# A change to a kernel

A Trainium2 kernel in raw Bass. Each change is traced through the code before it is run; then its result is given, and at the end why.

## The inputs

From the reference program:

~~~python
D_MODEL = 1024
BATCH = 1
SEQ = 512
DEPTH = 2
N_MEM = 256
N_MIXERS = 2
N_GLA = (DEPTH + 1) // 2
N_CONV = DEPTH // 2
GLA_HEADS = 4
GLA_DK = 128
GLA_DV = 256
GLA_QK = GLA_HEADS * GLA_DK
GLA_V = GLA_HEADS * GLA_DV
GLA_GATE_RANK = 16
GLA_GATE_NORM = 16.0
GLA_CHUNK = 64
CONV_CH = D_MODEL
CONV_WIDTH = 31
MEM_HEADS = 4
MEM_DH = 128
MEM_W = MEM_HEADS * MEM_DH
D_FF = 2816
ALPHA = (2 * DEPTH) ** 0.25
BETA = (8 * DEPTH) ** -0.25
LN_EPS = 1e-5
RMS_EPS = 1e-6
GLA_IN = 2 * GLA_QK + 2 * GLA_V + GLA_GATE_RANK + MEM_W
GLA_OUT_IN = GLA_V + MEM_W
CONV_IN = 2 * CONV_CH + MEM_W
CONV_OUT_IN = CONV_CH + MEM_W
kernel_name = "hybrid_gla_conformer_deepnorm_memory"
_drawn_inputs = setup_inputs
def setup_inputs(seed: int = 0) -> dict:
    key = jax.random.key(seed)
    ks = jax.random.split(key, 20)
    nrm = lambda k, shape, s: jax.random.normal(k, shape, jnp.float32) * s
    return {
        "x": nrm(ks[0], (BATCH, SEQ, D_MODEL), 1.0),
        "mem": nrm(ks[1], (BATCH, N_MEM, D_MODEL), 1.0),
        "ln_g": 1.0 + nrm(ks[2], (DEPTH, 3, D_MODEL), 0.01),
        "ln_b": nrm(ks[3], (DEPTH, 3, D_MODEL), 0.01),
        "ffn1_w_gu": nrm(ks[4], (DEPTH, D_MODEL, 2 * D_FF), D_MODEL ** -0.5),
        "ffn1_w_down": nrm(ks[5], (DEPTH, D_FF, D_MODEL), BETA * D_FF ** -0.5),
        "ffn2_w_gu": nrm(ks[6], (DEPTH, D_MODEL, 2 * D_FF), D_MODEL ** -0.5),
        "ffn2_w_down": nrm(ks[7], (DEPTH, D_FF, D_MODEL), BETA * D_FF ** -0.5),
        "mem_w_kv": nrm(ks[8], (DEPTH, D_MODEL, 2 * MEM_W), D_MODEL ** -0.5),
        "gla_w_in": nrm(ks[9], (N_GLA, D_MODEL, GLA_IN), D_MODEL ** -0.5),
        "gla_w_gate2": nrm(ks[10], (N_GLA, GLA_GATE_RANK, GLA_QK), GLA_GATE_RANK ** -0.5),
        "gla_b_gate": nrm(ks[11], (N_GLA, GLA_QK), 0.01),
        "gla_g_onorm": 1.0 + nrm(ks[12], (N_GLA, GLA_DV), 0.01),
        "gla_w_out": nrm(ks[13], (N_GLA, GLA_OUT_IN, D_MODEL), BETA * GLA_OUT_IN ** -0.5),
        "conv_w_in": nrm(ks[14], (N_CONV, D_MODEL, CONV_IN), D_MODEL ** -0.5),
        "conv_w_dw": nrm(ks[15], (N_CONV, CONV_WIDTH, CONV_CH), CONV_WIDTH ** -0.5),
        "conv_b_dw": nrm(ks[16], (N_CONV, CONV_CH), 0.01),
        "conv_ln_g": 1.0 + nrm(ks[17], (N_CONV, CONV_CH), 0.01),
        "conv_ln_b": nrm(ks[18], (N_CONV, CONV_CH), 0.01),
        "conv_w_out": nrm(ks[19], (N_CONV, CONV_OUT_IN, D_MODEL), BETA * CONV_OUT_IN ** -0.5),
    }
def setup_inputs(seed=0):
    import zlib
    import numpy as np
    out = dict(_drawn_inputs(seed))
    spreads = {}
    factors = {'gla_w_gate2': 3.108,
     'gla_b_gate': 24.252,
     'gla_g_onorm': 55.629,
     'conv_b_dw': 8.0,
     'conv_ln_g': 53.668,
     'conv_ln_b': 54.165,
     'mem': 3.328,
     'mem_w_kv': 3.24}
    for name, (base, spread) in spreads.items():
        noise = np.random.default_rng([zlib.crc32(name.encode()), seed]).standard_normal(out[name].shape)
        drawn = base * np.exp(spread * noise) if base else spread * noise
        out[name] = __import__('jax').numpy.asarray(drawn.astype(out[name].dtype))
    for name, factor in factors.items():
        out[name] = (out[name] * factor).astype(out[name].dtype)
    return out
~~~

## The kernel

This version passes the check below. Parts that the changes do not touch are left out, as marked.

~~~python
from contextlib import ExitStack
import concourse.bass as bass
from concourse import mybir
ALU = mybir.AluOpType
ACT = mybir.ActivationFunctionType
F32 = mybir.dt.float32
F32R = mybir.dt.float32r
I32 = mybir.dt.int32
AX_X = mybir.AxisListType.X
P = 128
SEQ = 512
D = 1024
DK = D // P
# ... lines 14 to 16 left out
FF = 2816
FK = FF // P
# ... lines 19 to 23 left out
WIDTH = 31
# ... lines 25 to 41 left out
N_FFN = FK + 16
FFN_N = [8, 70, 108, 168]
GLA_N, GLA_OUT_N = 46, 62
CONV_N, CONV_OUT_N = 146, 160
DIAG_N = CONV_N + 10
# ... lines 47 to 53 stand in the diff
LN_ROW = {0: 0, 1: 1, 2: 2, 3: 3, 5: 4, 6: 5}
HALVED = [6, 6, 6, 6, DK, 6, 6]
UNIT = [0, 2, 4, 6, 8, 9, 11]
# ... lines 57 to 68 left out
def x_base(ln, h=1):
    return DK * (UNIT[ln] + h + 1)
# ... lines 71 to 73 left out
    return range(TB) if HALVED[ln] == DK else range(2 * h, 2 * h + 2)
RES_BASE = [0, 8, 24, 32, 40, 40, 56]
RES_PER = {0: 1, 1: 2, 2: 1, 3: 1, 5: 2, 6: 1}
# ... lines 77 to 82 stand in the diff
        def views(*specs):
            got = []
            with ExitStack() as part:
                for n, (name, shape, dt) in enumerate(specs):
                    got.append(part.enter_context(nc.sbuf_tensor(name, shape, dt)))
            return got
        def sb(name, shape, dt=F32):
            return ctx.enter_context(nc.sbuf_tensor(name, shape, dt))
        w_tap_hi = sb("w_tap_hi", [P, 2 * WIDTH], F32R)
        w_tap_lo = sb("w_tap_lo", [P, 2 * WIDTH], F32R)
        tiny = sb("tiny", [P, 72])
        prm = sb("prm", [P, ROWS])
        w_dw = sb("w_dw", [P, DK * WIDTH])
# ... lines 96 to 101 left out
        xlo = sb("xlo", [P, DK, SEQ], F32R)
        u = sb("u", [P, DK, SEQ])
        raw = sb("raw", [P, 2, 8, 256])
# ... lines 105 to 110 stand in the diff
        act_out = [scratch[:, 7, :], scratch[:, 8, :]]
        diag_rstd = rstd
        mean_sq, sq_mean, var, rs = tiny[:, 0:8], tiny[:, 8:12], tiny[:, 12:16], tiny[:, 16:20]
        rms_v, rms_r, minus_half = tiny[:, 20:36], tiny[:, 36:52], tiny[:, 52:68]
        row_max, neg_max, row_sum, inv_sum = (small[:, 4 * i:4 * i + 4] for i in range(4))
        xin, mem_in, mem_hi, mem_lo, kv_t, kv_v, rows_in, dw_in = views(
            ("xin", [P, TB, D], F32), ("mem_in", [P, MB, D], F32),
            ("mem_hi", [P, DK, NMEM], F32R), ("mem_lo", [P, DK, NMEM], F32R),
            ("kv_t", [P, DEPTH, 8, NMEM], F32), ("kv_v", [P, DEPTH, MB, 512], F32),
            ("rows_in", [ROWS, P], F32), ("dw_in", [WIDTH, D], F32))
# ... lines 121 to 152 left out
        rows_loaded, mem_loaded, x_loaded, consts, gate_w_loaded = (
            sem(n) for n in ("rows_loaded", "mem_loaded", "x_loaded", "consts", "gate_w_loaded"))
        raw_loaded = [sem("raw_loaded0"), sem("raw_loaded1")]
        hi_ready, lo_ready, w_used = sem("hi_ready"), sem("lo_ready"), sem("w_used")
        tr_done, tr_evac = sem("tr_done"), sem("tr_evac")
        mem_hi_ready, mem_ready = sem("mem_hi_ready"), sem("mem_ready")
        kv_evac, kvv_done, kvv_evac, kv_stored, kv_loaded = (
            sem(n) for n in ("kv_evac", "kvv_done", "kvv_evac", "kv_stored", "kv_loaded"))
        silu_done, mul_done, h_hi_done, h_done = (
            sem(n) for n in ("silu_done", "mul_done", "h_hi_done", "h_done"))
        y_even, y_evac, res_done, u0_ready, u_acc, q_acc, sq_done = (
            sem(n) for n in ("y_even", "y_evac", "res_done", "u0_ready", "u_acc", "q_acc", "sq_done"))
        shift_mm, shift_ready, stats_mm, stat_step, var_ready, rs_ready, rstd_diag, mean_mm, rstd_mm = (
            sem(n) for n in ("shift_mm", "shift_ready", "stats_mm", "stat_step", "var_ready",
                             "rs_ready", "rstd_diag", "mean_mm", "rstd_mm"))
        y_half, u_half, sq_half, q_half = (sem(n) for n in ("y_half", "u_half", "sq_half", "q_half"))
        centred, normed, affine_done, x_hi_ready, x_ready = (
            sem(n) for n in ("centred", "normed", "affine_done", "x_hi_ready", "x_ready"))
        gla_evac, z_mm, gate_act, gate_chain, vt_mm, v_evac, exps, prods = (
            sem(n) for n in ("gla_evac", "z_mm", "gate_act", "gate_chain", "vt_mm", "v_evac",
                             "exps", "prods"))
        scores_mm, max_done, neg_max_done, p_exp, inv_done, p_norm, pt_mm, pt_evac, mo_mm, mo_hi_done, mo_done = (
            sem(n) for n in ("scores_mm", "max_done", "neg_max_done", "p_exp", "inv_done", "p_norm",
                             "pt_mm", "pt_evac", "mo_mm", "mo_hi_done", "mo_done"))
        kdt_mm, kdt_evac, att_mm, att_evac, ds_mm, state_done, o_mm, o_read, ss_done = (
            sem(n) for n in ("kdt_mm", "kdt_evac", "att_mm", "att_evac", "ds_mm", "state_done",
                             "o_mm", "o_read", "ss_done"))
        reset_done, att_clear = sem("reset_done"), sem("att_clear")
        rms_mm, rms_var, rms_rs, rms_diag, rms_bcast, y_scaled, y_ready, y_hi_done, y_done, gla_masks = (
            sem(n) for n in ("rms_mm", "rms_var", "rms_rs", "rms_diag", "rms_bcast", "y_scaled",
# ... lines 183 to 188 stand in the diff
        fin_mm, fin_act, fin_dve, out_stored = (sem(n) for n in ("fin_mm", "fin_act", "fin_dve", "out_stored"))
        block = ctx.enter_context(nc.Block())
        @block.sync
# ... lines 192 to 198 stand in the diff
            def ffn(f):
                layer, which = divmod(f, 2)
                w_gu = a["ffn1_w_gu" if which == 0 else "ffn2_w_gu"][layer].rearrange("(k p) n -> p k n", p=P)
                w_dn = a["ffn1_w_down" if which == 0 else "ffn2_w_down"][layer].rearrange("(k p) n -> p k n", p=P)
                n0 = FFN_N[f]
                if f == 0:
                    for i in range(FK // 2):
                        load(n0 + 2 * i, 0, cols(w_gu, i * 256))
                        load(n0 + 2 * i + 1, 1, cols(w_gu, i * 256 + FF))
                        if i < 2 * len(TAPS_K):
# ... lines 209 to 223 stand in the diff
                for half, to in enumerate((whi, wlo)):
                    sp.dma_start(to[:, g % 2, 0:kc, :].bitcast(F32), diag_dram[g, half, :, 0:kc, :]).then_inc(diag_loaded[g % 2], 16)
            def out_proj(w, n0, free=None):
                w = w.rearrange("(k p) n -> p k n", p=P)
                wa, wb = w[:, B_K:B_K + A_K, :], w[:, 0:B_K, :]
                load(n0, 0, cols(wa, 0), free)
                load(n0 + 1, 1, cols(wa, 256), free)
                if free is not None:
# ... lines 232 to 239 left out
            def load_parameters():
                r0 = 0
                for name, rows in (("ln_g", DEPTH * 3 * DK), ("ln_b", DEPTH * 3 * DK), ("conv_b_dw", DK),
# ... lines 243 to 246 left out
                    sp.dma_start(rows_in[r0:r0 + rows, :], src).then_inc(rows_loaded, 16)
                    r0 += rows
                sp.dma_start(dw_in[:, :], a["conv_w_dw"][0]).then_inc(rows_loaded, 16)
            sp.dma_start(mem_in[:, :, :], a["mem"][0].rearrange("(b p) d -> p b d", p=P)).then_inc(mem_loaded, 16)
            for layer in range(DEPTH):
                w = a["mem_w_kv"][layer].rearrange("(k p) n -> p k n", p=P)
                for c in range(4):
                    n = KV_N + 4 * layer + c
                    load(n, n % 2, cols(w, c * 256))
                    if n == 1:
                        sp.dma_start(xin[:, :, :], a["x"][0].rearrange("(b p) d -> p b d", p=P)).then_inc(x_loaded, 16)
# ... lines 258 to 263 left out
            load(n + 2, 0, cols(w, 3344, P))
            load(n + 3, 1, cols(w, 3472, P))
            sp.wait_ge(x_ready, x_base(LN_FFN[0]) + DK)
            sp.wait_ge(kv_stored, 64)
            sp.dma_start(kv_of[0], kv_dram[0]).then_inc(kv_loaded, 16)
            with sp.Fori(0, 6) as i:
                load(n + 4 + 2 * i, 0, cols(w, i * 512))
                load(n + 5 + 2 * i, 1, cols(w, i * 512 + 256))
            out_proj(a["gla_w_out"][0], GLA_OUT_N)
            ffn(1)
# ... lines 274 to 290 stand in the diff
            out_proj(a["conv_w_out"][0], CONV_OUT_N, free=DIAG_N)
            ffn(3)
            to = out[0].rearrange("(b p) d -> p b d", p=P)
            for k in range(DK):
                sp.wait_ge(fin_act, k + 1)
                sp.dma_start(to[:, 0:2, k * P:(k + 1) * P], out_tok[:, k, 0:2, :]).then_inc(out_stored, 16)
            for k in range(DK):
                if k < 4:
                    sp.wait_ge(fin_dve, k + 1)
                else:
                    sp.wait_ge(fin_act, DK + k - 3)
                sp.dma_start(to[:, 2:4, k * P:(k + 1) * P], out_tok[:, k, 2:4, :]).then_inc(out_stored, 16)
            sp.wait_ge(out_stored, 16 * 2 * DK)
        @block.gpsimd
        def _(pool):
            def split_lo(n, s, kc=8, width=256, after_dve=False):
                pool.wait_ge(hi_ready, n + 1)
                if after_dve:
                    pool.wait_ge(lo_ready, n)
                nc.gpsimd.tensor_tensor(wlo[:, s, 0:kc, 0:width], raw[:, s, 0:kc, 0:width],
                                        whi[:, s, 0:kc, 0:width].bitcast(F32), ALU.subtract).then_inc(lo_ready, 1)
            def lo_of(base, ks, tok, lo, hi):
                for k in ks:
# ... lines 314 to 316 left out
                    nc.gpsimd.tensor_tensor(lo[:, k, tok], u[:, k, tok], hi[:, k, tok].bitcast(F32),
                                            ALU.subtract).then_inc(x_ready, 1)
# ... lines 319 to 322 left out
            def norm(ln):
# ... lines 324 to 326 left out
                lo_of(x_base(ln, 1), range(DK), tokens(ln, 1), xlo, xhi)
# ... lines 328 to 333 left out
            for k in range(DK):
                pool.wait_ge(mem_hi_ready, 2 * k + 2)
                nc.gpsimd.tensor_tensor(mem_lo[:, k, :], kv_t[:, 0, k, :],
# ... lines 337 to 343 stand in the diff
                g, kc = i // 2, TAPS_K[i // 2]
                if i:
                    pool.wait_ge(diag_stored, 16 * i)
                values = (w_tap_lo if i % 2 else w_tap_hi)[:, :].bitcast(F32).rearrange("p (t j) -> p j t", t=2)
# ... lines 348 to 387 left out
        def _(act):
            def split_hi(turn, s, kc=8, width=256, late=False, used=None):
                n = 2 * turn + s
                if isinstance(n, int) and n >= N_CHUNKS:
                    return
                if not isinstance(n, int) or n >= 2:
                    act.wait_ge(w_used, n - 1 if used is None else used)
                loads = turn + 1 if not isinstance(turn, int) or n < DIAG_N else turn - 1
                if late:
                    loads = turn - 1
                act.wait_ge(raw_loaded[s], 16 * loads)
                nc.scalar.copy(whi[:, s, 0:kc, 0:width], raw[:, s, 0:kc, 0:width]).then_inc(hi_ready, 1)
            def ffn_pair(f, i, nxt):
                t0 = FFN_N[f] // 2
                act.wait_ge(w_used, FFN_N[f] + 2 * i + 1)
                split_hi(t0 + i + 1, 0, 8 if nxt else DOWN_K[0], late=f == 3)
                for t in range(2):
                    if not isinstance(i, int) or f + i > 0:
                        act.wait_ge(h_done, FK * f + 2 * i)
                    nc.scalar.activation(act_out[t], bank[t][:, :], ACT.Silu).then_inc(silu_done, 1)
                act.wait_ge(w_used, FFN_N[f] + 2 * i + 2)
                split_hi(t0 + i + 1, 1, 8 if nxt else DOWN_K[1], late=f == 3)
                if isinstance(i, int) and f + i == 0:
                    act.wait_ge(kv_stored, 64)
# ... lines 412 to 417 stand in the diff
                    if d == 0:
                        act.wait_ge(u0_ready, ln + 1)
                    else:
                        act.wait_ge(y_evac, Y_BASE[ln] + d + 1)
                    if d >= 2:
                        act.wait_ge(q_acc, ACC_BASE[ln] + max(1, d - 2))
                    nc.scalar.activation(sq[t], u[:, d, :], ACT.Square).then_inc(sq_done, 1)
            def half_squares(ln, h, ds):
                tok = tokens(ln, h)
                for d in ds:
# ... lines 428 to 436 left out
            def spare_split_hi(f):
                n = FFN_N[f] + FK + 14
                act.wait_ge(w_used, FFN_N[f] + FK)
                act.wait_ge(raw_loaded[0], 16 * (n // 2 + 1 if f < 3 else n // 2 - 1))
                nc.scalar.copy(spare_hi[:, 0:DOWN_K[2], :], raw[:, 0, 0:DOWN_K[2], :]).then_inc(hi_ready, 1)
# ... lines 442 to 467 left out
            def affine(ln, h, ks, hi, g_row, b_row, func=ACT.Identity):
                tok, done = tokens(ln, h), DK * (UNIT[ln] + h)
                def rounded(k):
                    act.wait_ge(affine_done, done + k + 1)
                    nc.scalar.copy(hi[:, k, tok], u[:, k, tok]).then_inc(x_hi_ready, 1)
# ... lines 473 to 509 left out
            def probs_back(m, h):
# ... lines 511 to 515 left out
                nc.scalar.copy(probs_t[:, 0, :], bank[6][:, :]).then_inc(pt_evac, 1)
                if m == 1:
                    act.wait_ge(pt_mm, 2 * g + 2)
                    nc.scalar.copy(probs_t[:, 1, :], bank[7][:, :]).then_inc(pt_evac, 1)
            def mo_hi_copy(m, h):
                g = HEADS * m + h
                act.wait_ge(mo_mm, g + 1)
                nc.scalar.copy(mo_hi_of[m][:, h, :], bank[7][:, :]).then_inc(mo_hi_done, 1)
            def x_part(k0):
                for k in range(k0, k0 + 4):
                    act.wait_ge(tr_done, 1 + DK + k)
                    nc.scalar.copy(u[:, k, :], bank[4 + k % 4][:, :]).then_inc(tr_evac, 1)
                    act.wait_ge(tr_evac, 1 + k)
                    nc.scalar.copy(xhi[:, k, :], u[:, k, :]).then_inc(x_hi_ready, 1)
            for k in range(DK):
                act.wait_ge(tr_done, 1 + k)
                nc.scalar.copy(kv_t[:, 0, k, :], bank[4 + k % 4][:, 0:NMEM]).then_inc(mem_hi_ready, 1)
                act.wait_ge(mem_hi_ready, 2 * k + 1)
                nc.scalar.copy(mem_hi[:, k, :], kv_t[:, 0, k, :]).then_inc(mem_hi_ready, 1)
                if k % 4 == 3:
                    split_hi(0, k // 4)
            for n in range(8):
                act.wait_ge(w_used, n + 1)
                split_hi(n // 2 + 1, n % 2)
                for t in range(2):
                    if n == 0 and t == 0:
                        act.wait_ge(mem_ready, DK)
                    nc.scalar.copy(kv_t[:, n // 4, 2 * (n % 4) + t, :], bank[2 * (n % 2) + t][:, 0:NMEM]).then_inc(kv_evac, 1)
                if n < 2:
                    x_part(4 * n)
                if n == 2:
                    act.wait_ge(tr_done, 2 * DK + 1)
                    nc.scalar.copy(prm[:, :], bank[4][:, 0:ROWS]).then_inc(tr_evac, 1)
# ... lines 549 to 555 stand in the diff
            act.wait_ge(kvv_evac, 4)
            for layer in range(DEPTH):
                act.dma_start(kv_dram[layer, :, 0:1024],
# ... lines 559 to 564 left out
            def step(j, kc=8, width=256):
                act.wait_ge(w_used, GLA_N + j + 1)
# ... lines 567 to 587 left out
            def to_sbuf(dst, b):
                nc.scalar.copy(dst, bank[b][:, :]).then_inc(gla_evac, 1)
# ... lines 590 to 593 left out
            nc.scalar.copy(a_t, bank[2][0:RANK, :]).then_inc(gla_evac, 1)
# ... lines 595 to 602 left out
            for j in range(8):
                if j < 6:
                    step(4 + j)
                else:
                    act.wait_ge(w_used, GLA_N + 4 + j + 1)
# ... lines 608 to 626 left out
            def kd_evac(h):
                act.wait_ge(kdt_mm, h + 1)
                nc.scalar.copy(bk[:, h, :], bank[4][:, :]).then_inc(kdt_evac, 1)
            kd_evac(0)
            for h in range(HEADS):
                if h + 1 < HEADS:
                    kd_evac(h + 1)
                for e, tmp in ((0, exp_a), (1, exp_b)):
                    b = bank[2 * (h % 2) + e][:, :]
                    act.wait_ge(o_mm, 2 * h + e + 1)
                    nc.scalar.copy(u[:, 2 * h + e, :], b).then_inc(o_read, 1)
# ... lines 638 to 640 left out
            for j in range(4):
# ... lines 642 to 644 left out
                for k in (range(0, 4) if j == 2 else range(4, 8) if j == 3 else ()):
# ... lines 646 to 648 left out
                    nc.scalar.copy(y_hi[:, k, :], u[:, k, :]).then_inc(y_hi_done, 1)
# ... lines 650 to 653 left out
            def conv_step(j, kc=8):
                act.wait_ge(w_used, CONV_N + j + 1)
                split_hi(t0 + (j + 2) // 2, j % 2, kc)
            def a_copies(i):
                for t in range(2):
                    nc.scalar.copy(conv_in[:, 2 * i + t, PAD:PAD + SEQ], bank[t][:, :]).then_inc(conv_evac, 1)
            def sigmoids(i):
                if i:
                    act.wait_ge(glu_done, 2 * i)
                for t in range(2):
                    nc.scalar.activation(act_out[t], bank[2 + t][:, :], ACT.Sigmoid).then_inc(conv_evac, 1)
# ... lines 665 to 682 stand in the diff
                act.wait_ge(glu_done, 4 + t + 1)
# ... lines 684 to 712 stand in the diff
            ffn(3)
            ln = LN_FFN[3]
            def last_affine(h, *ks):
                affine(ln, h, ks, None, ROW_G + LN_ROW[ln] * DK, ROW_B + LN_ROW[ln] * DK)
            def to_tokens(h, ks):
                for k in ks:
                    act.wait_ge(fin_mm, DK * h + k + 1)
                    nc.scalar.copy(out_tok[:, k, 2 * h:2 * h + 2, :],
# ... lines 721 to 729 left out
        def _(dve):
            def split_lo(n, s, kc=8, width=256):
                dve.wait_ge(hi_ready, n + 1)
                if not isinstance(n, int) or n:
                    dve.wait_ge(lo_ready, n)
                nc.vector.tensor_tensor(wlo[:, s, 0:kc, 0:width], raw[:, s, 0:kc, 0:width],
                                        whi[:, s, 0:kc, 0:width].bitcast(F32), ALU.subtract).then_inc(lo_ready, 1)
            def ffn_pair(f, i, nxt=True):
                split_lo(FFN_N[f] + 2 * i + 2, 0, 8 if nxt else DOWN_K[0])
                for t in range(2):
                    dve.wait_ge(w_used, FFN_N[f] + 2 * i + 2)
                    dve.wait_ge(silu_done, FK * f + 2 * i + t + 1)
                    nc.vector.tensor_tensor(act_out[t], act_out[t], bank[2 + t][:, :], ALU.mult).then_inc(mul_done, 1)
                split_lo(FFN_N[f] + 2 * i + 3, 1, 8 if nxt else DOWN_K[1])
                for t in range(2):
                    dve.wait_ge(h_hi_done, FK * f + 2 * i + t + 1)
# ... lines 746 to 751 stand in the diff
                dve.wait_ge(y_evac, Y_BASE[ln] + d + 1)
                if isinstance(d, int) and d == 1:
# ... lines 754 to 758 left out
            def add_square(ln, d, t):
                dve.wait_ge(sq_done, Y_BASE[ln] + d + 1)
                if isinstance(d, int) and d == 1:
# ... lines 762 to 765 left out
            def take_shift(ln):
                dve.wait_ge(y_evac, Y_BASE[ln] + 1)
                dve.wait_ge(shift_ready, ln + 1)
                nc.vector.tensor_tensor(u[:, 0, :], u[:, 0, :], shift, ALU.subtract).then_inc(u0_ready, 1)
            def scaled_x(ln, d):
# ... lines 771 to 774 left out
                else:
                    nc.vector.scalar_tensor_tensor(out=u[:, d, :], in0=src[:, d, :], scalar=ALPHA, in1=shift,
                                                   op0=ALU.mult, op1=ALU.subtract).then_inc(res_done, 1)
# ... lines 778 to 781 left out
            def residual_pair(ln, p, n_used, coef, banks):
                for t in range(2):
# ... lines 784 to 790 left out
                    else:
                        dve.wait_ge(w_used, n_used)
# ... lines 793 to 799 left out
            def half_block(ln, h, d, n_used, coef, banks):
                tok, no = tokens(ln, h), half_no(ln, h, d)
                dve.wait_ge(res_done, RES_BASE[ln] + RES_PER[ln] * (d + 1))
                if h == 1 and d == 7:
                    dve.wait_ge(w_used, n_used)
# ... lines 805 to 822 left out
            def norm_by_halves(ln, n_used, coef, banks, n, width=256):
# ... lines 824 to 836 left out
                if n is not None:
                    split_lo(n + 1, 1, 8, width)
                norm(ln, 1)
            def spare_split_lo(n):
                dve.wait_ge(hi_ready, n + 1)
                dve.wait_ge(lo_ready, n)
                nc.vector.tensor_tensor(spare_lo[:, 0:DOWN_K[2], :], raw[:, 0, 0:DOWN_K[2], :],
                                        spare_hi[:, 0:DOWN_K[2], :].bitcast(F32), ALU.subtract).then_inc(lo_ready, 1)
# ... lines 845 to 850 stand in the diff
                    else:
                        split_lo(n0 + 4 * p + 2, 0, DOWN_K[2])
                    split_lo(n0 + 4 * p + 3, 1, DOWN_K[3])
                    if p < 3:
                        split_lo(n0 + 4 * p + 4, 0, DOWN_K[0])
                        residual_pair(ln, p, n0 + 4 * p + 4, 0.5, DOWN_BANKS[p])
                        split_lo(n0 + 4 * p + 5, 1, DOWN_K[1])
# ... lines 858 to 870 left out
            def norm(ln, h):
# ... lines 872 to 880 left out
                nc.vector.tensor_tensor(var[:, part], mean_sq[:, c0 + nb:c0 + 2 * nb], sq_mean[:, part],
                                        ALU.subtract).then_inc(stat_step, 1)
# ... lines 883 to 906 left out
            def maxima(m, h):
                g = HEADS * m + h
                for j in range(2):
                    dve.wait_ge(scores_mm, 2 * g + j + 1)
                    nc.vector.tensor_reduce(row_max[:, 2 * j:2 * j + 2],
                                            bank[4 + j][:, :].rearrange("p (b m) -> p b m", b=2),
                                            AX_X, ALU.max).then_inc(max_done, 1)
                dve.wait_ge(max_done, 2 * g + 2)
                nc.vector.tensor_scalar(neg_max, row_max, -MEM_SCALE, None, ALU.mult).then_inc(neg_max_done, 1)
            def normalise(m, h):
                g = HEADS * m + h
                probs = pp_of[m][:, 0:1024].rearrange("p (b m) -> p b m", b=TB)
                dve.wait_ge(p_exp, 4 * g + 4)
                nc.vector.reciprocal(inv_sum, row_sum).then_inc(inv_done, 1)
                dve.wait_ge(inv_done, g + 1)
                for b in range(TB):
                    nc.vector.tensor_scalar(probs[:, b, :], probs[:, b, :], inv_sum[:, b:b + 1], None,
                                            ALU.mult).then_inc(p_norm, 1)
# ... lines 925 to 931 left out
            def mo_lo_part(m, h):
                dve.wait_ge(mo_hi_done, HEADS * m + h + 1)
                nc.vector.tensor_tensor(mo_lo_of[m][:, h, :], bank[7][:, :], mo_hi_of[m][:, h, :].bitcast(F32),
                                        ALU.subtract).then_inc(mo_done, 1)
# ... lines 936 to 938 left out
            dve.wait_ge(x_ready, x_base(LN_FFN[0]) + DK)
# ... lines 940 to 942 left out
            def gate(h):
# ... lines 944 to 947 left out
                nc.vector.tensor_tensor(gate_t, gate_t, exp_a, ALU.subtract).then_inc(gate_chain, 1)
                dve.wait_ge(gate_chain, 3 * h + 3)
                nc.vector.tensor_tensor_scan(bk[:, h, :], reset, gate_t, 0.0, ALU.mult, ALU.add).then_inc(gate_chain, 1)
            def decayed(h):
# ... lines 952 to 957 left out
                nc.vector.tensor_tensor(gate_t.rearrange("p (c s) -> p c s", s=CHUNK),
                                        b_h[:, :, CHUNK - 1:CHUNK].to_broadcast([P, NCH, CHUNK]), b_h,
                                        ALU.subtract).then_inc(prods, 1)
# ... lines 961 to 1020 left out
            for h in range(HEADS):
# ... lines 1022 to 1030 left out
                for k in (2 * h, 2 * h + 1):
                    dve.wait_ge(y_hi_done, k + 1)
                    nc.vector.tensor_tensor(y_lo[:, k, :], u[:, k, :], y_hi[:, k, :].bitcast(F32),
# ... lines 1034 to 1039 stand in the diff
                dve.wait_ge(conv_evac, c_evac)
                for t in range(2):
                    nc.vector.tensor_tensor(conv_in[:, 2 * i + t, PAD:PAD + SEQ], conv_in[:, 2 * i + t, PAD:PAD + SEQ],
                                            act_out[t], ALU.mult).then_inc(glu_done, 1)
            def cin_lo_parts():
                for t in range(2):
                    dve.wait_ge(cin_hi_done, t + 1)
# ... lines 1047 to 1058 stand in the diff
                            nc.vector.tensor_scalar(u[:, c, :], src, w, prm[:, ROW_BDW + c:ROW_BDW + c + 1],
                                                    ALU.mult, ALU.add).then_inc(taps_done, 1)
                        else:
                            dve.wait_ge(taps_done, 2 * WIDTH * i + 2 * (j - 1) + t + 1)
                            nc.vector.scalar_tensor_tensor(out=u[:, c, :], in0=src, scalar=w, in1=u[:, c, :],
                                                           op0=ALU.mult, op1=ALU.add).then_inc(taps_done, 1)
                    for step, *which in between.get(j, ()):
                        step(*which)
            def take_out_shift(i):
                for t in range(2):
                    d = 2 * i + t
                    if d == 0:
                        take_shift(LN_CONV)
# ... lines 1072 to 1108 stand in the diff
            residual_out(LN_CONV_OUT, CONV_OUT_N)
            ffn(3)
            for k in range(4):
# ... lines 1112 to 1115 left out
        def _(pe):
            def mm3(to, s, k, t, hi, lo, start, stop):
                w = slice(t * P, t * P + P)
                nc.tensor.matmul(to, whi[:, s, k, w], hi, start=start, stop=False)
                nc.tensor.matmul(to, whi[:, s, k, w], lo, start=False, stop=False)
                return nc.tensor.matmul(to, wlo[:, s, k, w], hi, start=False, stop=stop)
            def mm3_half(h, to, w_hi, w_lo, k, t, hi, lo, k_in, start, stop):
                w, tok = slice(t * P, t * P + P), slice(HALF * h, HALF * h + HALF)
                nc.tensor.matmul(to[:, tok], w_hi[:, k, w], hi[:, k_in, tok], start=start, stop=False, skip_group_check=True)
# ... lines 1125 to 1132 stand in the diff
                    for k in range(DK):
                        for t, b in enumerate(banks):
                            last = mm3(bank[b][:, :], s, k, t, xhi[:, k, :], xlo[:, k, :], k == 0, k == DK - 1)
                last.then_inc(w_used, 1)
            def by_halves(s, banks, hi, lo, ready, start):
                for k in range(DK + 1):
                    if k < DK:
                        pe.wait_ge(x_hi_ready, ready + k + 1)
                        for t, b in enumerate(banks):
                            for half in (whi, wlo):
                                nc.tensor.matmul(bank[b][:, :], half[:, s, k, t * P:t * P + P], hi[:, k, 0:SEQ],
                                                 start=(start and k == 0 and half is whi), stop=False)
                    if k:
                        pe.wait_ge(x_ready, ready + k)
# ... lines 1147 to 1176 left out
            def fed_half(ln, h, s, banks):
                tok, base = tokens(ln, h), x_base(ln, h)
                for k in range(DK + 1):
# ... lines 1180 to 1185 left out
                    if k:
                        pe.wait_ge(x_ready, base + k)
# ... lines 1188 to 1193 left out
            def first_chunks(ln, n, banks0, banks1):
                for h in range(2):
                    pe.wait_ge(lo_ready, n + 1)
                    last = fed_half(ln, h, 0, banks0)
                    if h:
                        last.then_inc(w_used, 1)
                    else:
                        pe.wait_ge(lo_ready, n + 2)
# ... lines 1202 to 1207 left out
                    if h:
                        last.then_inc(w_used, 1)
            def ffn_pair(f, i, between=None):
                n = FFN_N[f] + 2 * i
                if not isinstance(i, int):
                    pe.wait_ge(silu_done, FK * f + 2 * i)
# ... lines 1214 to 1219 left out
                if not isinstance(i, int):
                    pe.wait_ge(mul_done, FK * f + 2 * i)
                chunk(n + 1, 1, (2, 3))
            def down_pair(f, p):
                ln, n = LN_FFN[f], FFN_N[f] + FK + 4 * p
                k0 = 0
                for c, kc in enumerate(DOWN_K):
                    pe.wait_ge(lo_ready, n + c + 1)
                    if p == 0:
                        pe.wait_ge(h_done, FK * f + k0 + kc)
# ... lines 1230 to 1482 left out
            for h in range(HEADS):
# ... lines 1484 to 1489 left out
                for e in range(2):
                    to = bank[2 * (h % 2) + e]
                    if h >= 2:
                        pe.wait_ge(o_read, 4 * (h - 2) + 2 * e + 2)
                    cols = slice(h * 256 + e * P, h * 256 + (e + 1) * P)
# ... lines 1495 to 1532 left out
            def diag_chunk(g):
                pe.wait_ge(diag_loaded[g % 2], 32 * (g // 2 + 1))
                if g == 0:
                    pe.wait_ge(cin_done, 2)
                    pe.wait_ge(conv_evac, 20)
                for j in range(TAPS_K[g]):
                    tap = 8 * g + j
                    for t in range(2):
                        last = mm3(bank[2 + t][:, :], g % 2, j, t, cin_hi[:, t, tap:tap + SEQ], cin_lo[:, t, tap:tap + SEQ],
                                   tap == 0, tap == WIDTH - 1)
                last.then_inc(w_used, 1)
# ... lines 1544 to 1550 stand in the diff
            pe.wait_ge(conv_evac, 9)
            scores(1, 0)
            pe.wait_ge(conv_evac, 10)
            conv_chunk(6)
            transposes(1, 0)
            pe.wait_ge(conv_evac, 12)
# ... lines 1557 to 1563 left out
            pe.wait_ge(conv_evac, 18)
# ... lines 1565 to 1575 left out
            pe.wait_ge(shift_ready, LN_CONV + 1)
            out_a(LN_CONV_OUT, CONV_OUT_N, 0, 1, mo_hi_c, mo_lo_c)
            pe.wait_ge(conv_evac, 22)
# ... lines 1579 to 1625 left out
~~~

## The check

Each version is built for the chip and then run in the instruction-level simulator with its race detector on. The run must end, and the outputs must be finite and agree with the reference within bounds. A version can fail by a data race, a semaphore race, a deadlock, NaN or inf, wrong values, a read of memory that it has not written, or a refusal by the build. The simulator fills memory that was never written with NaN and refuses most reads of bytes that still belong to an earlier tile.

## Change 1, to the kernel above

~~~diff
--- before.py
+++ after.py
@@ -47,7 +47,9 @@
 N_CHUNKS = 206
 DOWN_K = [4, 4, 7, 7]
 A_K, B_K = 4, 8
-PE_C = 6
+PE_C = 4
+EARLY = 10
+CONV_COLS = [0, D, 256, D + 256, 2 * D, 2 * D + 256, 512, 512 + D, 768, 768 + D]
 TAPS_K = [8, 8, 8, 7]
 LN_FFN = [0, 2, 3, 6]
 LN_GLA_OUT, LN_CONV, LN_CONV_OUT = 1, 4, 5
@@ -77,6 +79,7 @@
 def build(nc, a, out):
     kv_dram = nc.dram_tensor("kv_scratch", (DEPTH, P, 2048), F32, kind="Internal").ap()
     diag_dram = nc.dram_tensor("diag_scratch", (len(TAPS_K), 2, P, 8, 2 * P), F32, kind="Internal").ap()
+    lo_dram = nc.dram_tensor("lo_scratch", (EARLY, 2, P, 4, 256), F32, kind="Internal").ap()
     with ExitStack() as ctx:
         def sem(name):
             return ctx.enter_context(nc.semaphore(name))
@@ -105,6 +108,8 @@
         whi = sb("whi", [P, 2, 8, 256], F32R)
         wlo = sb("wlo", [P, 2, 8, 256], F32R)
         diag_tmp, = views(("diag_tmp", [P, 8, 2 * P], F32R))
+        early_raw, early_hi, early_lo = views(
+            ("early_raw", [P, 4, 256], F32), ("early_hi", [P, 4, 256], F32R), ("early_lo", [P, 4, 256], F32R))
         scratch = sb("scratch", [P, 9, SEQ])
         usum, qsum, shift, delta, rstd = (scratch[:, i, :] for i in range(5))
         sq = [scratch[:, 5, :], scratch[:, 6, :]]
@@ -183,6 +188,9 @@
                              "y_ready", "y_hi_done", "y_done", "gla_masks"))
         diag_built, diag_stored = sem("diag_built"), sem("diag_stored")
         diag_loaded = [sem("diag_loaded0"), sem("diag_loaded1")]
+        early_loaded, early_hi_done, early_done, early_stored = (
+            sem(n) for n in ("early_loaded", "early_hi_done", "early_done", "early_stored"))
+        conv_lo_loaded = [sem("conv_lo_loaded0"), sem("conv_lo_loaded1")]
         conv_evac, glu_done, taps_done, conv_pad, tap_split, cin_hi_done, cin_done = (
             sem(n) for n in ("conv_evac", "glu_done", "taps_done", "conv_pad", "tap_split",
                              "cin_hi_done", "cin_done"))
@@ -192,7 +200,10 @@
         def _(sp):
             def load(n, s, src, free=None):
                 if not isinstance(n, int) or n >= 2:
-                    sp.wait_ge(lo_ready, n - 1 if free is None else free)
+                    if free is None:
+                        sp.wait_ge(lo_ready, n - 1)
+                    else:
+                        sp.wait_ge(hi_ready, free)
                 sp.dma_start(raw[:, s, 0:src.shape[1], 0:src.shape[2]], src).then_inc(raw_loaded[s], 16)
             def cols(w, c0, width=256):
                 return w[:, :, bass.ds(c0, width)]
@@ -209,15 +220,40 @@
                             sp.wait_ge(diag_built, i + 1)
                             sp.dma_start(diag_dram[i // 2, i % 2], diag_tmp[:, :, :].bitcast(F32)).then_inc(diag_stored, 16)
                 else:
-                    with sp.Fori(0, FK // 2) as i:
+                    def gate_and_up(i):
                         load(n0 + 2 * i, 0, cols(w_gu, i * 256))
                         load(n0 + 2 * i + 1, 1, cols(w_gu, i * 256 + FF))
+                    def early_load(e):
+                        sp.dma_start(early_raw[:, :, :], cols(w_conv[:, 4 * (f - 1):4 * f, :], e * 256)).then_inc(early_loaded, 16)
+                    def early_store(e):
+                        to = lo_dram[bass.ds(e, 1), f - 1].rearrange("e p k n -> p (e k) n")
+                        sp.dma_start(to, early_lo[:, :, :].bitcast(F32)).then_inc(early_stored, 16)
+                    w_conv = a["conv_w_in"][0].rearrange("(k p) n -> p k n", p=P)
+                    if f < 3:
+                        gate_and_up(0)
+                        gate_and_up(1)
+                        sp.wait_ge(x_ready, x_base((LN_GLA_OUT, LN_FFN[1])[f - 1]) + DK)
+                        early_load(0)
+                        with sp.Fori(2, FK // 2) as i:
+                            gate_and_up(i)
+                            sp.wait_ge(early_done, EARLY * (f - 1) + i)
+                            early_store(i - 2)
+                            early_load(i - 1)
+                    else:
+                        with sp.Fori(0, FK // 2) as i:
+                            gate_and_up(i)
                 n0 += FK
-                with sp.Fori(0, 4) as p:
+                def down(p):
                     k = 0
                     for c, kc in enumerate(DOWN_K):
+                        if isinstance(p, int) and 0 < f < 3 and c == 2:
+                            sp.wait_ge(early_done, EARLY * f + 1)
+                            early_store(EARLY - 1)
                         load(n0 + 4 * p + c, c % 2, cols(w_dn[:, k:k + kc, :], p * 256))
                         k += kc
+                down(0)
+                with sp.Fori(1, 4) as p:
+                    down(p)
             def diagonals(g):
                 kc = TAPS_K[g]
                 sp.wait_ge(w_used, DIAG_N + g - 1)
@@ -274,17 +310,17 @@
             ffn(2)
             w = a["conv_w_in"][0].rearrange("(k p) n -> p k n", p=P)
             n = CONV_N
-            with sp.Fori(0, 2) as i:
-                load(n + 2 * i, 0, cols(w, i * 256))
-                load(n + 2 * i + 1, 1, cols(w, i * 256 + D))
-            load(n + 4, 0, cols(w, 2 * D))
-            load(n + 5, 1, cols(w, 2 * D + 256))
+            for j in range(4):
+                load(n + j, j % 2, cols(w, CONV_COLS[j]))
             sp.wait_ge(x_ready, x_base(LN_FFN[2]) + DK)
             sp.dma_start(kv_of[1], kv_dram[1]).then_inc(kv_loaded, 16)
-            load(n + 6, 0, cols(w, 768))
-            load(n + 7, 1, cols(w, 768 + D))
-            load(n + 8, 0, cols(w, 512))
-            load(n + 9, 1, cols(w, 512 + D))
+            sp.wait_ge(early_stored, 16 * (2 * EARLY + 1))
+            for j in range(2, 10):
+                sp.wait_ge(w_used, n + j - 1)
+                sp.dma_start(wlo[:, j % 2, :, :].rearrange("p (e k) n -> p e k n", e=2).bitcast(F32),
+                             lo_dram[CONV_COLS[j] // 256].rearrange("e p k n -> p e k n")).then_inc(conv_lo_loaded[j % 2], 16)
+                if j < 8:
+                    load(n + j + 2, j % 2, cols(w, CONV_COLS[j + 2]), free=n + j + 1)
             sp.wait_ge(diag_stored, 16 * 2 * len(TAPS_K))
             diagonals(0)
             diagonals(1)
@@ -337,7 +373,7 @@
                                         mem_hi[:, k, :].bitcast(F32), ALU.subtract).then_inc(mem_ready, 1)
             lo_of(0, range(DK), slice(0, SEQ), xlo, xhi)
             pool.wait_ge(tap_split, 1)
-            nc.gpsimd.tensor_tensor(w_tap_lo[:, :], w_dw[:, PE_C * WIDTH:DK * WIDTH], w_tap_hi[:, :].bitcast(F32),
+            nc.gpsimd.tensor_tensor(w_tap_lo[:, :], w_dw[:, PE_C * WIDTH:(PE_C + 2) * WIDTH], w_tap_hi[:, :].bitcast(F32),
                                     ALU.subtract).then_inc(tap_split, 1)
             pool.wait_ge(tap_split, 2)
             for i in range(2 * len(TAPS_K)):
@@ -412,6 +448,9 @@
                 for t in range(2):
                     act.wait_ge(mul_done, FK * f + 2 * i + t + 1)
                     nc.scalar.copy(h_hi[:, bass.ds(2 * i + t, 1), :], act_out[t].rearrange("p (a s) -> p a s", a=1)).then_inc(h_hi_done, 1)
+                if f in (1, 2) and not (isinstance(i, int) and i == 0):
+                    act.wait_ge(early_loaded, 16 * (EARLY * (f - 1) + i))
+                    nc.scalar.copy(early_hi[:, :, :], early_raw[:, :, :]).then_inc(early_hi_done, 1)
             def squares(ln, p):
                 for t in range(2):
                     d = 2 * p + t
@@ -549,7 +588,7 @@
                     act.wait_ge(tr_done, 2 * DK + 2)
                     nc.scalar.copy(w_dw[:, :], bank[5][:, 0:DK * WIDTH]).then_inc(tr_evac, 1)
                     act.wait_ge(tr_evac, DK + 2)
-                    nc.scalar.copy(w_tap_hi[:, :], w_dw[:, PE_C * WIDTH:DK * WIDTH]).then_inc(tap_split, 1)
+                    nc.scalar.copy(w_tap_hi[:, :], w_dw[:, PE_C * WIDTH:(PE_C + 2) * WIDTH]).then_inc(tap_split, 1)
             for j in range(4):
                 act.wait_ge(kvv_done, j + 1)
                 nc.scalar.copy(kv_v[:, j // 2, j % 2, :], bank[4 + j][:, :]).then_inc(kvv_evac, 1)
@@ -665,18 +704,20 @@
             for i in range(2):
                 conv_step(2 * i)
                 a_copies(i)
+                act.wait_ge(w_used, CONV_N + 2 * i + 2)
+                sigmoids(i)
                 conv_step(2 * i + 1)
-                sigmoids(i)
             for c in range(2):
                 conv_step(4 + c)
                 for t in range(2):
                     nc.scalar.copy(qm_c[:, 2 * c + t, :], bank[2 * c + t][:, :]).then_inc(conv_evac, 1)
             exps_of(1, 0)
             conv_step(6)
-            a_copies(3)
+            a_copies(2)
             probs_back(1, 0)
+            act.wait_ge(w_used, CONV_N + 8)
+            sigmoids(2)
             conv_step(7)
-            sigmoids(2)
             mo_hi_copy(1, 0)
             exps_of(1, 1)
             for t in range(2):
@@ -684,29 +725,30 @@
                 nc.scalar.copy(cin_hi[:, t, :], conv_in[:, PE_C + t, :]).then_inc(cin_hi_done, 1)
             act.sem_inc(hi_ready, len(TAPS_K))
             act.wait_ge(w_used, DIAG_N - 1)
-            a_copies(2)
+            a_copies(3)
             probs_back(1, 1)
             act.wait_ge(w_used, DIAG_N)
             sigmoids(3)
             shift_copy(LN_CONV, 0)
             mo_hi_copy(1, 1)
             exps_of(1, 2)
+            squares(LN_CONV, 0)
             probs_back(1, 2)
-            squares(LN_CONV, 0)
+            squares(LN_CONV, 1)
             mo_hi_copy(1, 2)
             exps_of(1, 3)
-            squares(LN_CONV, 1)
             split_hi(CONV_OUT_N // 2, 0, A_K)
             probs_back(1, 3)
-            split_hi(CONV_OUT_N // 2, 1, A_K)
+            act.wait_ge(w_used, DIAG_N + len(TAPS_K))
             for t in range(2):
                 c = PE_C + t
                 nc.scalar.activation(u[:, c, :], bank[2 + t][:, :], ACT.Identity,
                                      bias=prm[:, ROW_BDW + c:ROW_BDW + c + 1]).then_inc(conv_evac, 1)
             mo_hi_copy(1, 3)
+            split_hi(CONV_OUT_N // 2, 1, A_K)
             squares(LN_CONV, 2)
+            squares(LN_CONV, 3)
             split_hi(CONV_OUT_N // 2 + 1, 0, B_K)
-            squares(LN_CONV, 3)
             split_hi(CONV_OUT_N // 2 + 1, 1, B_K)
             affine(LN_CONV, 0, range(DK), c_hi, ROW_CG, ROW_CB, ACT.Silu)
             out_proj(LN_CONV_OUT, CONV_OUT_N)
@@ -746,6 +788,11 @@
                     nc.vector.tensor_tensor(h_lo[:, bass.ds(2 * i + t, 1), :], act_out[t].rearrange("p (a s) -> p a s", a=1),
                                             h_hi[:, bass.ds(2 * i + t, 1), :].bitcast(F32),
                                             ALU.subtract).then_inc(h_done, 1)
+                if f in (1, 2) and not (isinstance(i, int) and i == 0):
+                    dve.wait_ge(early_hi_done, EARLY * (f - 1) + i)
+                    dve.wait_ge(early_stored, 16 * (EARLY * (f - 1) + i))
+                    nc.vector.tensor_tensor(early_lo[:, :, :], early_raw[:, :, :], early_hi[:, :, :].bitcast(F32),
+                                            ALU.subtract).then_inc(early_done, 1)
             def blk(x, d):
                 return x[:, bass.ds(d, 1), :].rearrange("p a s -> p (a s)")
             def add_sum(ln, d):
@@ -845,6 +892,8 @@
             def residual_ffn(f, ln, n0):
                 if f == 0:
                     dve.wait_ge(diag_stored, 16 * 2 * len(TAPS_K))
+                elif f < 3:
+                    dve.wait_ge(early_stored, 16 * (EARLY * f + 1))
                 for p in range(4):
                     if p == 3:
                         spare_split_lo(n0 + 14)
@@ -1034,6 +1083,8 @@
                                             ALU.subtract).then_inc(y_done, 1)
             split_lo(GLA_OUT_N + 2, 0)
             residual_out(LN_GLA_OUT, GLA_OUT_N)
+            dve.sem_inc(early_done, 1)
+            dve.sem_inc(early_stored, 16)
             ffn(1)
             ffn(2)
             def glu(i, c_evac):
@@ -1047,12 +1098,12 @@
                     nc.vector.tensor_tensor(cin_lo[:, t, :], conv_in[:, PE_C + t, :], cin_hi[:, t, :].bitcast(F32),
                                             ALU.subtract).then_inc(cin_done, 1)
             def after_diagonals():
-                dve.sem_inc(lo_ready, len(TAPS_K))
+                dve.sem_inc(lo_ready, 8 + len(TAPS_K))
             def taps(i, between):
                 dve.wait_ge(glu_done, (2, 4, 8)[i])
                 for j in range(WIDTH):
                     for t in range(2):
-                        c = 2 * i + t
+                        c = (0, 2, 6)[i] + t
                         src = conv_in[:, c, j:j + SEQ]
                         w = w_dw[:, c * WIDTH + j:c * WIDTH + j + 1]
                         if j == 0:
@@ -1072,37 +1123,36 @@
                         continue
                     nc.vector.tensor_tensor(u[:, d, :], u[:, d, :], shift, ALU.subtract).then_inc(y_evac, 1)
                     add_sum(LN_CONV, d)
+            def pe_blocks():
+                dve.wait_ge(conv_evac, 22)
+                take_out_shift(2)
             def add_squares(i):
                 if i:
                     add_square(LN_CONV, 2 * i, 0)
                 add_square(LN_CONV, 2 * i + 1, 1)
             dve.wait_ge(x_ready, x_base(LN_FFN[2]) + DK)
             dve.wait_ge(conv_pad, 1)
-            n0 = CONV_N
-            split_lo(n0 + 2, 0)
-            split_lo(n0 + 3, 1)
             glu(0, 4)
-            taps(0, {7: [(split_lo, n0 + 4, 0)], 14: [(split_lo, n0 + 5, 1), (glu, 1, 8)], 20: [(split_lo, n0 + 6, 0)],
-                     25: [(maxima, 1, 0)], 27: [(split_lo, n0 + 7, 1)], 28: [(normalise, 1, 0)]})
+            taps(0, {14: [(glu, 1, 8)], 29: [(maxima, 1, 0)]})
             dve.wait_ge(taps_done, 2 * WIDTH)
             dve.sem_inc(y_evac, 1)
-            taps(1, {5: [(split_lo, n0 + 8, 0)],
-                     14: [(maxima, 1, 1), (mo_lo_part, 1, 0), (split_lo, n0 + 9, 1), (glu, 3, 16), (normalise, 1, 1)],
-                     17: [(cin_lo_parts,), (after_diagonals,)], 27: [(mo_lo_part, 1, 1), (maxima, 1, 2)],
-                     30: [(normalise, 1, 2), (glu, 2, 20)]})
+            taps(1, {2: [(normalise, 1, 0)], 15: [(maxima, 1, 1), (glu, 2, 16), (mo_lo_part, 1, 0)],
+                     18: [(cin_lo_parts,), (after_diagonals,), (normalise, 1, 1)]})
             dve.wait_ge(taps_done, 4 * WIDTH)
+            glu(3, 20)
+            mo_lo_part(1, 1)
+            maxima(1, 2)
             take_out_shift(0)
+            normalise(1, 2)
             take_out_shift(1)
-            taps(2, {6: [(mo_lo_part, 1, 2), (maxima, 1, 3)], 8: [(add_squares, 0)],
-                     10: [(normalise, 1, 3)], 16: [(add_squares, 1)], 19: [(split_lo, CONV_OUT_N, 0, A_K)],
-                     25: [(split_lo, CONV_OUT_N + 1, 1, A_K), (mo_lo_part, 1, 3)]})
+            taps(2, {6: [(add_squares, 0)], 13: [(mo_lo_part, 1, 2), (maxima, 1, 3)], 15: [(normalise, 1, 3)],
+                     18: [(add_squares, 1)], 25: [(split_lo, CONV_OUT_N, 0, A_K)], 28: [(mo_lo_part, 1, 3)],
+                     29: [(pe_blocks,)], 30: [(split_lo, CONV_OUT_N + 1, 1, A_K)]})
             dve.wait_ge(taps_done, 6 * WIDTH)
-            take_out_shift(2)
-            dve.wait_ge(conv_evac, 22)
             take_out_shift(3)
             add_squares(2)
+            add_squares(3)
             split_lo(CONV_OUT_N + 2, 0)
-            add_squares(3)
             norm(LN_CONV, 0)
             split_lo(CONV_OUT_N + 3, 1)
             dve.wait_ge(x_ready, x_base(LN_CONV, 0) + DK)
@@ -1125,8 +1175,9 @@
                 nc.tensor.matmul(to[:, tok], w_hi[:, k, w], lo[:, k_in, tok], start=False, stop=False, skip_group_check=True)
                 return nc.tensor.matmul(to[:, tok], w_lo[:, k, w], hi[:, k_in, tok], start=False, stop=stop,
                                         skip_group_check=True)
-            def chunk(n, s, banks, ready=None):
-                pe.wait_ge(lo_ready, n + 1)
+            def chunk(n, s, banks, ready=None, split=True):
+                if split:
+                    pe.wait_ge(lo_ready, n + 1)
                 if ready is not None:
                     last = by_halves(s, banks, xhi, xlo, ready, True)
                 else:
@@ -1544,7 +1595,9 @@
             def conv_chunk(j, read=None):
                 if read is not None:
                     pe.wait_ge(conv_evac, read)
-                chunk(n0 + j, j % 2, (2 * (j % 2), 2 * (j % 2) + 1))
+                pe.wait_ge(hi_ready, n0 + j + 1)
+                pe.wait_ge(conv_lo_loaded[j % 2], 16 * (j // 2))
+                chunk(n0 + j, j % 2, (2 * (j % 2), 2 * (j % 2) + 1), split=False)
             first_chunks(LN_FFN[2], n0, (0, 1), (2, 3))
             for j in range(2, 6):
                 conv_chunk(j, 2 * (j - 1))
~~~

### Trace

1. The diff in order:
- Constants: `PE_C` 6→4, `EARLY = 10`, `CONV_COLS`; new DRAM `lo_dram`.
- Views `early_raw/hi/lo`, 4 KiB each, taken after `diag_tmp` is freed and before `scratch`; new semaphores `early_*`, `conv_lo_loaded`.
- SP: `load(free=)` now waits on `hi_ready`; ffn 1 and 2 load early conv weights and store their low parts; `down(0)` is peeled; conv loads the low parts from DRAM into `wlo`.
- Pool/ACT: tap slices; early high copy; conv evacuation order.
- DVE: early subtract, `early_stored` wait, two `sem_inc`, conv splits removed, taps reordered to blocks (0, 2, 6).
- PE: `chunk(split=)`, `conv_chunk` waits on `hi_ready` and `conv_lo_loaded`.

2. Space and aliasing. `views` frees its tensors on exit, so the early views share addresses with `scratch`: 12 KiB covers slots 0-5 (`usum, qsum, shift, delta, rstd, sq[0]`). `act_out` is slots 7 and 8, so it is outside. No SBUF growth. Does the preceding norm still use slots 0-5? SP waits `x_ready >= x_base(...) + DK` before `early_load(0)`: f=1 gives 8*4+8 = 40, f=2 gives 8*6+8 = 56, both after the last affine of that norm. Every later early write chains from that load. At the far end, `dve.wait_ge(early_stored, 16 * (EARLY * f + 1))` holds the residual that begins the next norm. Shift and squares follow the residual. Closed.

3. Early counts. DVE starts with `sem_inc(early_done, 1)` and `sem_inc(early_stored, 16)`. For f=1, i=1: ACT waits `early_loaded` 16, which is load 0; DVE needs `early_stored` 16, its own; `early_done` becomes 2. SP i=2 waits 2, issues store 0 and load 1. Pair i=2 needs loaded 32 and stored 32: met. Middle i=6: SP waits 6 = 1+5, store 4, load 5. Last i=10: SP waits 10, store 8, load 9; pair 10 leaves `early_done` 11; `down(0)` at c=2 waits 11 and stores 9, so `early_stored` is 176. f=2 starts at 11 and 176: i=1 needs 16*(10+1) = 176. It ends at 21 and 336. The conv wait 16*21 = 336 matches. One load and one store are in flight at a time, so partial DMA counts cannot mix. Whether the DVE and ACT loops peel i=0 lies in omitted lines; the printed test `isinstance(i, int) and i == 0` fits a peeled trip.

4. Could SP block itself? `gate_and_up(1)` needs `lo_ready` n0+1 and n0+2, both splits issued before `norm(ln, 1)`, so `x_ready` can come afterwards. Iteration i issues raw loads 2i and 2i+1 before waiting for pair i-1, whose splits use exactly those chunks. `down(0)` issues c=0,1, which pair 10 splits, before waiting on pair 10. No cycle.

5. Early buffer reuse. A load of `early_raw` follows `early_done`, which follows ACT's copy through `early_hi_done`. ACT rewrites `early_hi` only after that load. DVE rewrites `early_lo` after its store. Clean.

6. DRAM layout. Store e of half f-1 covers k = 4(f-1)..4f-1, columns 256e. Columns are 2*1024+512 = 2560 = 10*256. `CONV_COLS[j] // 256` is 0,4,1,5,8,9,2,6,3,7. The load view `e p k n -> p e k n` onto `p (e k) n` gives k = 4e+k. Correct. The `(e k)` merge in the store has e of size 1. The partition is dim 0, as the Trainium skill requires of an SBUF-side DMA.

7. Conv chunk handshakes. j=2: SP waits `w_used` n+1 (chunk 0 finished), fills `wlo` slot 0; PE waits `conv_lo_loaded[0]` 16. j=9: `w_used` n+8, PE waits 64, the fourth load of slot 1. A slot's next load waits for the chunk that waited for its previous one. Raw: `load(n+j+2, free=n+j+1)` waits for chunk j's high copy, now raw's only reader. `lo_ready` goes 148 + 12 = 160 = `CONV_OUT_N`.

8. Conv deadlock walk. `conv_evac` still totals 4, 8, 12, 16, 20, 22. `sigmoids(1)` needs `glu_done` 2 from `glu(0,4)`; `sigmoids(2)` needs 4 from tap 14 of `taps(0)`. `probs_back(1,0)` needs `normalise(1,0)` at tap 2 of `taps(1)`, which follows `exps_of(1,0)`. `glu(2,16)` needs `sigmoids(2)`, behind that. `cin_hi` waits `glu_done` 5 and 6, blocks 4 and 5 = `PE_C`. `glu(3,20)` needs `probs_back(1,1)`, fed at tap 18. No cycle there.

9. Tail. `squares(1)` needs `q_acc` 1 from tap 6 of `taps(2)`; that needs `squares(0)`, now earlier. `pe_blocks` at tap 29 needs `conv_evac` 22, after w_used 160. `mo_lo_part(1,3)` at 28 follows ACT's copy. `squares(2)` needs `y_evac` of blocks 4, 5 from tap 29; `squares(3)` needs `take_out_shift(3)` and `add_square(4)`. DVE then does `add_squares(3)` before `split_lo(CONV_OUT_N + 2)`, matching ACT's order. Sums run in block order 0..7; taps of 6 and 7 are awaited by `6 * WIDTH`.

10. `act.sem_inc(hi_ready, len(TAPS_K))` adds 4, while PE now waits `hi_ready` 156 for chunk 9. Can the 4 meet that wait before chunk 9's copy ends? The old DVE `split_lo(n0 + 9)` preceded the `glu(3, 16)` that ACT waits on, which proved the copy finished. Now `sigmoids(2)` precedes `conv_step(7)`, so `glu_done` 6 does not prove it. Between copy and increment stand `mo_hi_copy(1,0)`, `exps_of(1,1)` and two `cin_hi` copies, all on ACT. The Trainium skill states ScalarE's queue is strict FIFO, yet warns a sequencer-side increment may fire before earlier work completes. In time, the copy is separated by a wait on `maxima(1,1)` and by `glu_done`. Whether `exps_of` holds a closing wait is in omitted lines. This stays a possible fault, not a certain one.

11. Other `sem_inc`: `early_done` and `early_stored` have no earlier increments, so nothing can be confused. `lo_ready` +12 follows PE's use of chunks 0 and 1 through `conv_evac`. Closed.

12. Weighing. Counts, layout, aliasing and order all close. The remaining risk is a semaphore race on `hi_ready` at value 156, depending on how the increment is ordered behind ACT's copy. The riskiest new access, the early DMA over the norm scratch, is closed by the `x_ready` wait and by the `early_stored` wait in `residual_ffn`. The forecast is a pass, with the `hi_ready` increment as the main doubt.

Verdict before the run: it passes the check (chance of passing: 62 in 100).

### Result

The version passed the check.

## Why change 1 passed

A near version deadlocked:

~~~text
DeadlockException: Deadlock detected!
simulate(): machine quiescent with 9 timeline(s) still parked — deadlock:
  Core 0: DVE waits for ACT, ACT waits for SP, SP waits for DVE.
  The program has branches, so an instruction said to be still to come may never run.
  Core 0: DVE is stuck at I-3680 (EventSemaphore, just before kernel.py:773): hi_ready (Sem107) is 92 and must be >= 93. ACT I-1848 (TensorCopy, kernel.py:431) would add 1, but ACT is stuck at it; 78 more instructions would add to it.
[cut]
~~~

From that version to this one:

~~~diff
--- before.py
+++ after.py
@@ -240,15 +240,19 @@
                             early_store(i - 2)
                             early_load(i - 1)
-                        sp.wait_ge(early_done, EARLY * f + 1)
-                        early_store(EARLY - 1)
                     else:
                         with sp.Fori(0, FK // 2) as i:
                             gate_and_up(i)
                 n0 += FK
-                with sp.Fori(0, 4) as p:
+                def down(p):
                     k = 0
                     for c, kc in enumerate(DOWN_K):
+                        if isinstance(p, int) and 0 < f < 3 and c == 2:
+                            sp.wait_ge(early_done, EARLY * f + 1)
+                            early_store(EARLY - 1)
                         load(n0 + 4 * p + c, c % 2, cols(w_dn[:, k:k + kc, :], p * 256))
                         k += kc
+                down(0)
+                with sp.Fori(1, 4) as p:
+                    down(p)
             def diagonals(g):
                 kc = TAPS_K[g]
~~~

The easiest place to break is the hand-over from the early pieces to the down loads. `down(0)` keeps it right by loading c=0 and c=1 before `sp.wait_ge(early_done, EARLY * f + 1)`, which it reaches only at `c == 2`.

Pair 10 of `ffn_pair` splits those two chunks as its "next" work, and only afterwards does its early subtract raise `early_done` to 11.

The near version waited for 11 before any down load. For f=1 the first down chunk is 70 + 22 = 92. DVE opens pair 10 with `split_lo(FFN_N[f] + 2 * i + 2, 0, ...)`, which waits `hi_ready` 93, and the message shows 92 where 93 is needed. ACT is stuck at the copy that would add the 1, likely in `split_hi` on `raw_loaded`. SP, which would issue that load, likely sits in the removed wait for a DVE subtract still behind `split_lo`. That is the printed cycle DVE, ACT, SP.

The rule comes from the code: each queue passes its waits in program order. The other counts also agree: early totals of 21 and 336, and `lo_ready` from 148 to 160.

The trace in hindsight. The forecast was right. Step 4 decided it: "`down(0)` issues c=0,1, which pair 10 splits, before waiting on pair 10" is exactly what the near version lacked.

Step 3 left the loop peeling to omitted lines, and step 10 left `exps_of` there. Step 10's doubt was that four `hi_ready` increments might meet the wait for 156 early. The race detector reported nothing there in this run. Steps 8 and 9 leaned on unseen PE and `exps_of` lines; the run ended, so no deadlock occurred in the simulator.

To carry over. When a side pipeline is woven into a load queue, check that the queue's wait for the last trip's side result comes after the prefetch loads which that same trip must split first.
